# A change to a kernel

A Trainium2 kernel in raw Bass. Each change is traced through the code before it is run; then its result is given, and at the end why.

## The inputs

From the reference program:

~~~python
D_MODEL = 1024
BATCH = 1
SEQ = 256
DEPTH = 2
CHUNK = 64
Q_BLOCK = 128
D_SSM = 512
SSM_GROUP = 16
N_GROUPS = D_SSM // SSM_GROUP
STATE = 64
N_HEADS = 8
HEAD_DIM = 64
D_ATTN = N_HEADS * HEAD_DIM
IDX_HEADS = 8
IDX_DIM = 32
TOPK_MAX = 256
IDX_SCALE = (IDX_HEADS ** -0.5) * (IDX_DIM ** -0.5)
ATTN_SCALE = HEAD_DIM ** -0.5
N_BUCKETS = 32
MAX_DIST = 128
D_FF = 2816
N_BRANCH = 2
IN_SIZES = (D_SSM, D_ATTN, D_ATTN, D_ATTN, IDX_HEADS * IDX_DIM, IDX_DIM, IDX_HEADS, D_MODEL, D_MODEL)
D_IN = sum(IN_SIZES)
ALPHA = (2 * DEPTH) ** 0.25
BETA = (8 * DEPTH) ** -0.25
LN_EPS = 1e-5
kernel_name = "hybrid_s5_dsa_macaron_deepnorm"
_drawn_inputs = setup_inputs
def setup_inputs(seed: int = 0) -> dict:
    key = jax.random.key(seed)
    ks = jax.random.split(key, 24)
    nrm = lambda k, shape, scale: jax.random.normal(k, shape, jnp.float32) * scale
    L_ = DEPTH
    lam_im0 = jnp.pi * jnp.arange(STATE, dtype=jnp.float32)
    return {
        "x": nrm(ks[0], (BATCH, SEQ, D_MODEL), 1.0),
        "ffn1_w_up": nrm(ks[1], (L_, D_MODEL, 2 * D_FF), D_MODEL ** -0.5),
        "ffn1_w_down": nrm(ks[2], (L_, D_FF, D_MODEL), BETA * D_FF ** -0.5),
        "ln1_g": 1.0 + nrm(ks[3], (L_, D_MODEL), 0.02),
        "ln1_b": nrm(ks[4], (L_, D_MODEL), 0.02),
        "w_in": nrm(ks[5], (L_, D_MODEL, D_IN), D_MODEL ** -0.5),
        "ssm_lam_re": -0.5 + nrm(ks[6], (L_, N_GROUPS, STATE), 0.01),
        "ssm_lam_im": lam_im0 + nrm(ks[7], (L_, N_GROUPS, STATE), 0.01),
        "ssm_log_dt": jax.random.uniform(ks[8], (L_, N_GROUPS), jnp.float32,
                                         math.log(1e-3), math.log(1e-1)),
        "ssm_b_re": nrm(ks[9], (L_, N_GROUPS, STATE, SSM_GROUP), (2 * SSM_GROUP) ** -0.5),
        "ssm_b_im": nrm(ks[10], (L_, N_GROUPS, STATE, SSM_GROUP), (2 * SSM_GROUP) ** -0.5),
        "ssm_c_re": nrm(ks[11], (L_, N_GROUPS, SSM_GROUP, STATE), STATE ** -0.5),
        "ssm_c_im": nrm(ks[12], (L_, N_GROUPS, SSM_GROUP, STATE), STATE ** -0.5),
        "ssm_d": nrm(ks[13], (L_, D_SSM), 1.0),
        "ssm_w_glu": nrm(ks[14], (L_, D_SSM, D_SSM), D_SSM ** -0.5),
        "w_branch": nrm(ks[15], (L_, N_BRANCH, D_SSM, D_MODEL), BETA * D_SSM ** -0.5),
        "w_out": nrm(ks[16], (L_, D_MODEL, D_MODEL), BETA * D_MODEL ** -0.5),
        "ln2_g": 1.0 + nrm(ks[17], (L_, D_MODEL), 0.02),
        "ln2_b": nrm(ks[18], (L_, D_MODEL), 0.02),
        "ffn2_w_up": nrm(ks[19], (L_, D_MODEL, 2 * D_FF), D_MODEL ** -0.5),
        "ffn2_w_down": nrm(ks[20], (L_, D_FF, D_MODEL), BETA * D_FF ** -0.5),
        "ln3_g": 1.0 + nrm(ks[21], (L_, D_MODEL), 0.02),
        "ln3_b": nrm(ks[22], (L_, D_MODEL), 0.02),
        "rel_bias": nrm(ks[23], (N_BUCKETS, N_HEADS), 0.5),
    }
def setup_inputs(seed=0):
    import zlib
    import numpy as np
    out = dict(_drawn_inputs(seed))
    spreads = {}
    factors = {'ssm_lam_re': 64.0,
     'ssm_lam_im': 64.0,
     'ssm_log_dt': 64.0,
     'ssm_b_re': 64.0,
     'ssm_b_im': 64.0,
     'ssm_c_re': 64.0,
     'ssm_c_im': 64.0,
     'ssm_w_glu': 3.725,
     'rel_bias': 4.518}
    for name, (base, spread) in spreads.items():
        noise = np.random.default_rng([zlib.crc32(name.encode()), seed]).standard_normal(out[name].shape)
        drawn = base * np.exp(spread * noise) if base else spread * noise
        out[name] = __import__('jax').numpy.asarray(drawn.astype(out[name].dtype))
    for name, factor in factors.items():
        out[name] = (out[name] * factor).astype(out[name].dtype)
    return out
~~~

## The kernel

This version passes the check below. Parts that the changes do not touch are left out, as marked.

~~~python
import math
from contextlib import ExitStack
import concourse.bass as bass
from concourse import mybir
F32 = mybir.dt.float32
F32R = mybir.dt.float32r
BF16 = mybir.dt.bfloat16
ALU = mybir.AluOpType
ACT = mybir.ActivationFunctionType
P = 128
SEQ = 256
D = 1024
# ... lines 13 to 15 left out
D_SSM = 512
SSM_GROUP = 16
N_GROUPS = D_SSM // SSM_GROUP
STATE = 64
N_HEADS = 8
# ... lines 21 to 37 left out
NJ = N_GROUPS // 2
NQ = D_SSM // P
# ... lines 40 to 45 left out
PROJ = [("u", 0, 512), ("idx", 2048, 296), ("q", 512, 512), ("k", 1024, 512), ("v", 1536, 512),
        ("gs", 2344, 512), ("gs", 2856, 512), ("ga", 3368, 512), ("ga", 3880, 512)]
NPROJ = len(PROJ)
PROJ_Q = 4 * NPROJ
BRANCH_Q = D_ATTN // P
GLU_Q = D_SSM // P // 2
OUT_Q = KT
MIX_Q = PROJ_Q + 2 * BRANCH_Q + GLU_Q + OUT_Q
MIX0 = FFN_Q
FFN2_0 = MIX0 + MIX_Q
LAYER_Q = FFN2_0 + FFN_Q
GLU0 = MIX0 + PROJ_Q
BRA0 = GLU0 + GLU_Q
BRS0 = BRA0 + BRANCH_Q
OUT0 = BRS0 + BRANCH_Q
PEEL = 3
LOOP_I = (NC_UP - PEEL) // 2
OLD_C = 2
TURN_H = {0: 0, 2: 1}
PAIR_IN = [(2, 0, 0), (2, 0, 3)]
TURN_AT = [(1, 1, 1), (2, 0, 1)]
TURNED = {2: 0, 3: 6}
IDX_AT = [(2, 1, 1), (2, 1, 3), (3, 0, 2)]
OUT_AT = [(5, 1, 1), (6, 0, 1), (7, 1, 1), (8, 0, 1)]
# ... lines 70 to 76 stand in the diff
END_K = 5
END_PIECES = [(0, 512), (512, 1024)]
START = 1
COMBOS = N_HEADS * NT
N_PAIRS = N_HEADS // 2
IDX_BATCH = [(0, range(0, 8)), (1, range(0, 4)), (1, range(4, 8))]
KEYS = [P, SEQ]
NEG_FILL = -1e30
TAKEN = -3e38
INV_2PI = 1.0 / (2 * math.pi)
MAGIC = 1.5 * 2 ** 23
TWO_PI_PARTS = [6.28125, 0.0019340515136718750, 1.2556659146e-06]
def build(nc, A, out):
    sem = nc.alloc_semaphore
    def sb(name, shape, dt=F32):
        return nc.alloc_sbuf_tensor(name, shape, dt)
    raw = sb("raw", [P, RAW, QW])
    ring_at = (nc.sbuf_base + 31) // 32 * 32
    whi = sb("whi", [P, RING, QW], F32R)
    wlo = sb("wlo", [P, RING, QW], F32R)
    x = sb("x", [P, NT, D])
    x_hl = sb("x_hl", [P, KT, 2, SEQ], F32R)
    xh, xl = x_hl[:, :, 0, :], x_hl[:, :, 1, :]
    tab_at = (nc.sbuf_base + 31) // 32 * 32
    tab_c = sb("tab_c", [P, NJ, HALF])
    tab_s = sb("tab_s", [P, NJ, HALF])
    y_hl = nc.alloc_sbuf_tensor_at("y_hl", [P, 2, NQ, SEQ], F32R, offset=tab_at)
    ys_hl = nc.alloc_sbuf_tensor_at("ys_hl", [P, 2, NQ, SEQ], F32R, offset=tab_at + 4 * NJ * HALF)
    y_h, y_l, ys_h, ys_l = y_hl[:, 0], y_hl[:, 1], ys_hl[:, 0], ys_hl[:, 1]
    b_t = sb("b_t", [P, NQ, 4, P])
    c_t = sb("c_t", [P, 4, NJ, 32])
    k0_t = sb("k0_t", [P, NQ, P])
# ... lines 109 to 118 left out
    small = sb("small", [P, 24, NJ])
    d_col = sb("d_col", [P, NQ])
# ... lines 121 to 145 left out
    b_raw = place("b_raw", [P, 2, NJ, 32])
    at_t = place("at_t", [P, 2, NQ, P])
    tmp = place("tmp", [P, P])
    params = place("params", [P, 3, NJ])
# ... lines 150 to 155 left out
    u_t = place("u_t", [P, NQ, SEQ])
# ... lines 157 to 182 left out
    glu = place("glu", [P, NQ, SEQ])
    ps = nc.alloc_psum_tensor("ps", [P, 8, 512], F32)
    bias_rows = nc.dram_tensor("bias_rows", (N_HEADS, 512), F32, kind="Internal").ap()
    a_rows = nc.dram_tensor("a_rows", (2 * NJ, P), F32, kind="Internal").ap()
# ... lines 187 to 190 left out
    S = {}
    for name in ("first_landed first_hi first_lo hi_done split_done pe_used rest_done ident_landed const_landed affine_landed const_ready tok_ready "
                 "xt_done xh_done x_ready up_done silu_done h_ready ht_done hh_done h_split acc_done "
                 "var_ready rstd_ready dve_chain pool_chain out_done bias_built bias_stored "
                 "tab_ready gate_low up_low gate_sum gate_silu up_sum up_h par_landed b_landed c_landed d_landed lam_ready "
                 "angle_ready sincos_ready a_ready at_done at_read a_stored a_landed bc_landed bt_ready ct_ready cg_ready k0_done k0_ready ca_ready "
                 "proj_done proj_read pt_done pt_read bu_done bu_read decay_ready scan_done states_ready y_used "
                 "idx_done relu_done weighted idx_added mask_ready mask_set s_done neg_max_ready exp_done prt_done prt_read "
                 "pv_done inv_ready prob_ready yah_done ya_split bra_read y_sum gelu_done yh_done y_split gm_done "
                 "tanh_done glu_ready ysh_done ys_split brs_done bra_done merged_ready mt_done mh_done m_split").split():
        S[name] = sem(name)
# ... lines 202 to 204 left out
    BU, PV, TB, YB = 2, 3, 5, 6
    TP = [5, 3]
    PT = 6
    def tok(i):
        return slice(i * P, (i + 1) * P)
# ... lines 210 to 230 left out
    def by_tokens(f, c):
        return OLD_C * f + c
    def by_features(f, c):
        return (NC_UP - OLD_C) * f + c - OLD_C
    def halves(b, g):
        banks = slice(UP_BANKS[b][g], UP_BANKS[b][g] + 2)
# ... lines 237 to 267 left out
    with block:
        @block.sync
        def _(sp):
            def load(passed, s, pairs):
                if s >= RAW:
                    sp.wait_ge(S["split_done"], used(s - RAW + 1) + passed)
                for dst, src in pairs:
                    sp.dma_start(dst, src).then_inc(raw_landed[s % RAW], 16)
# ... lines 276 to 283 left out
            def load_affine(l, dst, names):
                for j, name in enumerate(names):
                    sp.dma_start(dst[:, j, :], A[name][bass.ds(l, 1), :].partition_broadcast(P)
# ... lines 287 to 324 left out
            for l in range(DEPTH):
# ... lines 326 to 329 left out
                for c, (_, col, w) in enumerate(PROJ):
                    for q in range(4):
                        s = tile(l, c) + q
                        load(0, s, [(rows(s, w)[:, kk, :], w_in[l, :, 2 * q + kk, col:col + w])
# ... lines 334 to 344 left out
                sp.wait_ge(S["ya_split"], N_PAIRS * (l + 1))
                load_affine(l, affine_mix, ("ln2_g", "ln2_b"))
                ffn(l, 2, 3 * l + 2, mix(l, FFN2_0))
            for half in range(2):
                cols = slice(512 * half, 512 * half + 512)
# ... lines 350 to 356 left out
        def _(act):
# ... lines 358 to 371 left out
            def h_hi(f, c):
                act.wait_ge(S["ht_done"], by_tokens(f, c) + 1)
# ... lines 374 to 387 left out
            def feature_chunk(i, f, s, c, b):
# ... lines 389 to 397 left out
                nc.scalar.copy(hh[:, bass.ds(2 * c, 2), :], halves(b, 1)[0]).then_inc(S["hh_done"], 1)
# ... lines 399 to 402 left out
            def store_a(l):
                act.wait_ge(S["at_done"], l + 1)
                nc.scalar.copy(tmp[0:2 * NJ, :], ps[0:2 * NJ, 1, 0:P]).then_inc(S["at_read"], 1)
                act.wait_ge(S["at_read"], l + 1)
                act.dma_start(a_rows, tmp[0:2 * NJ, :]).then_inc(S["a_stored"], 16)
# ... lines 408 to 414 left out
            def ffn(f, s0, prep):
                for c in range(OLD_C):
# ... lines 417 to 419 left out
                h_hi(f, OLD_C - 1)
                for c in range(OLD_C, PEEL):
# ... lines 422 to 425 left out
                for k in range(HK - RING):
                    splits(s0 + UP_Q + RING + k, 1)
                    if prep is not None and k == TURN_A_AT:
                        store_a(prep)
            def proj_read(l, c, t):
                wait_proj(act, l, c, t)
                name, col, w = PROJ[c]
                src = ps[:, proj_bank(c, t), :]
                ins = None
                if name == "u":
                    ins = nc.scalar.copy(stg[:, c % 2, t, :], src)
                elif name == "idx":
                    nh = IDX_HEADS * IDX_DIM
                    nc.scalar.copy(stg[:, c % 2, t, 0:nh], src[:, 0:nh])
                    nc.scalar.copy(stg[:, c % 2, t, nh:nh + P].rearrange("p (r n) -> p r n", r=4),
                                   src[:, nh:nh + IDX_DIM].unsqueeze(1).to_broadcast([P, 4, IDX_DIM]))
                    ins = nc.scalar.mul(wi[:, t, :], src[:, nh + IDX_DIM:w], IDX_SCALE)
                elif name == "v":
                    ins = nc.scalar.copy(v_sb[:, t, :], src)
                else:
                    b, half = (0 if name == "gs" else 1), (c - 5) % 2
                    if half == 0:
                        act.wait_ge(S["states_ready"], NQ * l + 2 * b + t + 1)
                    ins = nc.scalar.activation(gates[:, t, b, half * 512:half * 512 + 512], src, ACT.Tanh,
                                               scale=0.5)
                ins.then_inc(S["proj_read"], 1)
            def turned_read(l, c):
                for b in range(2):
                    wait_proj(act, l, c, b)
                    src = ps[:, TURNED[c] + b, :].rearrange("p (m n) -> p m n", m=2)
                    if PROJ[c][0] == "q":
                        ins = nc.scalar.mul(q_t[:, 2 * b:2 * b + 2, :], src, ATTN_SCALE)
                    else:
                        ins = nc.scalar.copy(k_t[:, 2 * b:2 * b + 2, :], src)
                    ins.then_inc(S["proj_read"], 1)
            def pt_read(l, c):
                for t in range(NT):
                    act.wait_ge(S["pt_done"], 4 * l + 2 * c + t + 1)
                    src = ps[:, PT + t, :].rearrange("p (k n) -> p k n", k=4)
                    if c == 1:
                        nc.scalar.copy(qi_t[:, :, tok(t)], src[:, 0:2, :])
                        ins = nc.scalar.copy(ki_t[:, tok(t)], src[:, 2, :])
                    else:
                        ins = nc.scalar.copy(u_t[:, :, tok(t)], src)
                    ins.then_inc(S["pt_read"], 1)
            def bu_copy(l, half):
                act.wait_ge(S["bu_done"], 2 * l + half + 1)
                for q in (2 * half, 2 * half + 1):
                    at = (q % 2) * SEQ
                    src = ps[:, BU:BU + 4, at:at + SEQ].rearrange("p r (v n) -> p v r n", v=2)
                    nc.scalar.copy(turned_in(q), src).then_inc(S["bu_read"], 1)
# ... lines 477 to 489 left out
            def load_bias(l, hd):
                src = bass.AP(bias_rows.tensor, hd * 512 + 1, [[1, P], [1, 3 * P]])
# ... lines 492 to 496 left out
                act.dma_start(bias_g[:, hd % 2, :], src).then_inc(g_landed[hd % 2], 16)
            def exp_probs(l, p):
# ... lines 499 to 506 left out
                if p + 1 < N_PAIRS:
                    load_bias(l, 2 * p + 2)
                    load_bias(l, 2 * p + 3)
            def set_masks():
                for e in range(2):
                    ins = nc.scalar.copy(ps[:, score_bank(e), 0:3 * P], mask[:, :])
                ins.then_inc(S["mask_set"], 1)
            def prt_read(l, p):
                act.wait_ge(S["prt_done"], N_PAIRS * l + p + 1)
                if p > 0:
                    act.wait_ge(S["pv_done"], N_PAIRS * l + p)
                for e in range(2):
                    ins = nc.scalar.copy(prob_t[:, e, :, :],
                                         ps[:, TP[e], 0:3 * P].rearrange("p (k n) -> p k n", n=P))
                ins.then_inc(S["prt_read"], 1)
            def normalize(l, p):
                act.wait_ge(S["inv_ready"], N_PAIRS * l + p + 1)
# ... lines 524 to 529 left out
            def ya_hi(l, p):
                act.wait_ge(S["pv_done"], N_PAIRS * l + p + 1)
# ... lines 532 to 534 left out
            def mixer(l):
# ... lines 536 to 546 left out
                relu_read(l, 0)
                splits(s + 8, 2)
                relu_read(l, 1)
                turned_read(l, 2)
                splits(s + 10, 2)
                relu_read(l, 2)
                splits(s + 12)
                turned_read(l, 3)
                load_bias(l, 0)
                load_bias(l, 1)
                proj_read(l, 4, 0)
                splits(s + 16)
                proj_read(l, 4, 1)
                load_table(ACT.Exp)
                proj_read(l, 5, 0)
                splits(s + 20, 2)
                proj_read(l, 5, 1)
                def gelu(g):
                    cols = slice(2 * g, 2 * g + 2)
                    act.wait_ge(S["y_sum"], 2 * l + g + 1)
                    nc.scalar.activation(u_t[:, cols, :], u_t[:, cols, :], ACT.Gelu_apprx_tanh
                                         ).then_inc(S["gelu_done"], 1)
                    act.wait_ge(S["gelu_done"], 2 * l + g + 1)
# ... lines 570 to 576 stand in the diff
                    p, rest = divmod(j - SCORES_AT, 4)
                    if rest == 0 and 0 <= p < N_PAIRS:
                        exp_probs(l, p)
                    if rest == 1 and 1 <= p < N_PAIRS:
                        ya_hi(l, p - 1)
# ... lines 582 to 597 stand in the diff
                for g in range(2):
                    if g == 0:
                        act.wait_ge(S["gm_done"], l + 1)
                    else:
                        act.wait_ge(S["pe_used"], used(mix(l, GLU0 + GLU_Q)))
                    nc.scalar.activation(glu[:, 2 * g:2 * g + 2, :],
                                         ps[:, 6 + g, :].rearrange("p (k n) -> p k n", k=2), ACT.Tanh,
                                         scale=0.5).then_inc(S["tanh_done"], 1)
                for g in range(2):
                    act.wait_ge(S["glu_ready"], 2 * l + g + 1)
                    nc.scalar.mul(ys_h[:, 2 * g:2 * g + 2, :], glu[:, 2 * g:2 * g + 2, :], 0.5
                                  ).then_inc(S["ysh_done"], 1)
                splits(mix(l, GLU0 + RING), GLU_Q)
                splits(mix(l, BRA0 + RING), BRANCH_Q)
                def m_hi(t):
                    act.wait_ge(S["mt_done"], NT * l + t + 1)
                    nc.scalar.mul(xh[:, :, tok(t)], merged_view(t), 0.5).then_inc(S["mh_done"], 1)
                m_hi(0)
                splits(mix(l, BRS0 + RING))
                m_hi(1)
                transition(3 * l + 2, mix(l, FFN2_0))
            def columns_hi(i, half):
                act.wait_ge(xt_landed[2 * i + half], 16)
# ... lines 621 to 644 left out
        def _(pe):
# ... lines 646 to 660 left out
            def h_transpose(f, c):
# ... lines 662 to 666 left out
                ins.then_inc(S["ht_done"], 1)
# ... lines 668 to 688 left out
                    pe.wait_ge(S["h_split"], steps(f, c - 2) + 1)
# ... lines 690 to 705 left out
            def opening():
                def product(a, ring, q, k, t, start=False, stop=False):
# ... lines 708 to 712 left out
                product(xh, whi, 0, 0, 0, start=True)
                pe.wait_ge(S["x_ready"], part(0, 0, 0))
                product(xl, whi, 0, 0, 0)
                pe.wait_ge(S["first_lo"], 1)
                product(xh, wlo, 0, 0, 0)
                pe.wait_ge(S["hi_done"], 1)
                product(xh, whi, 0, 1, 0)
                product(xl, whi, 0, 1, 0)
                wait_split(0)
                product(xh, wlo, 0, 1, 0)
                pe.wait_ge(S["xh_done"], part(0, 1, 0))
                for k in range(2):
                    product(xh, whi, 0, k, 1, start=k == 0)
                    product(xh, wlo, 0, k, 1)
                pe.wait_ge(S["x_ready"], part(0, 1, 0))
                for k in range(2):
                    ins = product(xl, whi, 0, k, 1)
                ins.then_inc(S["pe_used"], 1)
                for q in range(1, 4):
                    for t in range(NT):
# ... lines 733 to 735 left out
                        for k in (2 * q, 2 * q + 1):
                            for a in (xh, xl):
                                product(a, whi, q, k, t)
                        if t == 0:
                            wait_split(q)
                        for k in (2 * q, 2 * q + 1):
                            ins = product(xh, wlo, q, k, t, stop=k == KT - 1)
# ... lines 743 to 760 left out
            def last_tiles(s, k0, n, t, ah, al):
                for half in range(2):
                    cols = slice(half * 512, half * 512 + 512)
# ... lines 764 to 775 left out
                        pe.wait_ge(S["h_split"], steps(f, k // 2) + 1)
                    wait_split(s + k)
                    wide_k(s + k, k, 0, ah, al, ACC[0], n - 1)
                pe.wait_ge(S["h_split"], steps(f, NC_UP - 1) + 1)
# ... lines 780 to 784 left out
                    if prep is not None:
                        pe.wait_ge(S["at_read"], prep + 1)
                        pe.wait_ge(S["k0_ready"], prep + 1)
                    x_transpose(stage, 0)
                    last_tiles(s, n - LAST_K, n, 1, ah, al)
                else:
                    end_tiles(s, n - END_K, n, ah, al)
            def end_tiles(s, k0, n, ah, al):
                def piece(bank, a, b, tiles, start=False):
                    at = a % 512 if bank else 0
                    for k in tiles:
                        ins = split_mm(ps[:, bank, at:at + b - a], ah[:, k, tok(1)], al[:, k, tok(1)],
                                       whi[:, (s + k) % RING, a:b], wlo[:, (s + k) % RING, a:b],
                                       start and k == tiles[0], k == n - 1)
                        if bank == 0 or b - a == 512 and k >= n - END_K and k < n - LAST_K and a == 512:
                            ins.then_inc(S["pe_used"], 1)
                    return ins
                piece(ACC[1], 0, 512, range(k0, n)).then_inc(S["acc_done"], 1)
                piece(ACC[1] + 1, 512, 1024, range(k0, n - LAST_K))
                piece(ACC[1] + 1, 512, 768, range(n - LAST_K, n)).then_inc(S["rest_done"], 1)
                piece(0, 768, 1024, range(n - LAST_K, n), True)
            def turn_a(l, f):
                pe.wait_ge(S["a_ready"], l + 1)
                pe.wait_ge(S["h_split"], steps(f, NC_UP - 1) + 1)
                nc.tensor.transpose(ps[:, 1, 0:P], tmp[:, :], ident[:, :]).then_inc(S["at_done"], 1)
            def direct_terms(l):
                pe.wait_ge(S["b_landed"], 16 * (l + 1))
                pe.wait_ge(S["cg_ready"], NQ * (l + 1))
                for q in range(NQ):
                    for v in range(2):
                        for r in range(4):
                            rows = slice(32 * r, 32 * r + 32)
                            ins = nc.tensor.matmul(ps[rows, 0, 32 * q:32 * q + 32], b_raw[:, v, 4 * q + r, :],
                                                   c_t[:, v, 4 * q + r, :], start=v == 0, stop=v == 1)
                ins.then_inc(S["k0_done"], 1)
            def ffn(f, stage, s0, following, prep):
                if f == 0:
                    opening()
                else:
                    first_chunks(f, s0, stage)
                for c in range(OLD_C, PEEL):
                    feature_chunk(0, f, s0 + 4 * c, c, c % 2, c == OLD_C)
                with pe.Fori(0, LOOP_I) as i:
                    for e in range(2):
                        feature_chunk(i, f, s0 + 4 * (PEEL + e), 2 * i + PEEL + e, (PEEL + e) % 2)
                s = s0 + UP_Q
                pe.wait_ge(S["h_split"], steps(f, NC_UP - 2) + 1)
                for k in range(HK - RING):
                    wait_split(s + k)
                    for t in range(NT):
                        ins = wide_k(s + k, k, t, hh, hl, ACC[t], HK - 1)
                    ins.then_inc(S["pe_used"], 1)
                    if prep is not None and k == TURN_A_AT:
                        turn_a(prep, f)
# ... lines 839 to 846 left out
                        ins = nc.tensor.transpose(ps[:, PT + t, k * P:k * P + P],
                                                  stg[:, c % 2, t, k * P:k * P + P], ident[:, :])
                    ins.then_inc(S["pt_done"], 1)
            def ssm_in(l, half):
                if half == 0:
                    pe.wait_ge(S["pt_read"], 4 * l + 2)
                    pe.wait_ge(S["bt_ready"], l + 1)
                    pe.wait_ge(S["proj_read"], 2 * NPROJ * l + 4)
                else:
                    pe.wait_ge(S["bu_read"], NQ * l + 2)
                for q in (2 * half, 2 * half + 1):
                    u = u_t[:, q, :].rearrange("p (c e) -> p c e", e=2)
                    for v in range(2):
                        at = (q % 2) * SEQ + v * HALF
                        for e in range(2):
                            for r in range(4):
                                rows = slice(32 * r, 32 * r + 32)
                                ins = nc.tensor.matmul(ps[:, BU + r, at:at + HALF],
                                                       b_t[rows, q, 2 + v if e == 0 else v, :], u[rows, :, e],
                                                       start=e == 0, stop=e == 1)
                ins.then_inc(S["bu_done"], 1)
            def ssm_out(l, q):
                pe.wait_ge(S["states_ready"], NQ * l + q + 1)
                if q == 0:
                    pe.wait_ge(S["proj_read"], 2 * NPROJ * l + 8)
                    pe.wait_ge(S["k0_ready"], l + 1)
                    pe.wait_ge(S["ca_ready"], NQ * (l + 1))
                cols = slice(q * HALF, (q + 1) * HALF)
                nc.tensor.matmul(ps[:, YB, cols], k0_t[:, q, :],
                                 u_t[:, q, :].rearrange("p (c e) -> p c e", e=2)[:, :, 0], start=True, stop=False)
                for e in range(2):
                    for v in range(2):
                        for r in range(4):
                            ins = nc.tensor.matmul(ps[32 * r:32 * r + 32, YB + e, cols],
                                                   c_t[:, (2 if e == 0 else 0) + v, 4 * q + r, :],
                                                   h_st[:, q % 2, v, r, e:e + HALF], start=e == 1 and v == 0,
                                                   stop=v == 1)
                ins.then_inc(S["y_used"], 1)
            def idx_scores(l, n):
                i, heads = IDX_BATCH[n]
                if n == 0:
                    pe.wait_ge(S["pt_read"], 4 * l + 4)
                    pe.wait_ge(S["bu_read"], NQ * (l + 1))
                else:
                    pe.wait_ge(S["relu_done"], len(IDX_BATCH) * l + n)
                for hd in heads:
                    rows = slice(32 * (hd % 4), 32 * (hd % 4) + 32)
                    at = hd // 4 * P if n == 0 else 0
                    ins = nc.tensor.matmul(ps[:, BU + hd % 4, at:at + KEYS[i]], qi_t[rows, hd // 4, tok(i)],
                                           ki_t[rows, 0:KEYS[i]], start=True, stop=True)
                ins.then_inc(S["idx_done"], 1)
            def att_scores(l, p):
                if p == 0:
                    pe.wait_ge(S["proj_read"], 2 * NPROJ * l + 8)
                    pe.wait_ge(S["mask_ready"], NT * (l + 1))
                else:
                    pe.wait_ge(S["mask_set"], (N_PAIRS - 1) * l + p)
# ... lines 904 to 907 left out
                for i in range(NT):
                    for e in range(2):
                        rows = slice(64 * e, 64 * e + 64)
# ... lines 911 to 914 left out
            def prob_transpose(l, p):
                pe.wait_ge(S["prob_ready"], N_PAIRS * l + p + 1)
                if p > 0:
                    pe.wait_ge(S["ya_split"], N_PAIRS * l + p)
# ... lines 919 to 923 left out
            def att_values(l, p):
                pe.wait_ge(S["prt_read"], N_PAIRS * l + p + 1)
                for k in range(NT):
                    for e in range(2):
                        hd, dims = 2 * p + e, slice(HEAD_DIM * e, HEAD_DIM * e + HEAD_DIM)
                        keys = slice((2 * p + e) * HEAD_DIM, (2 * p + e + 1) * HEAD_DIM)
# ... lines 930 to 932 left out
            def attention(l, j):
                p, last = divmod(j - SCORES_AT, 4)
                if last == 0 and 0 <= p < N_PAIRS:
                    att_scores(l, p)
                p, last = divmod(j - TRANSPOSE_AT, 4)
                if last == 0 and 0 <= p < N_PAIRS:
                    prob_transpose(l, p)
                p, last = divmod(j - VALUES_AT, 4)
                if j == LAST_VALUES_AT:
                    att_values(l, N_PAIRS - 1)
                if last == 0 and 0 <= p < N_PAIRS - 1:
# ... lines 944 to 996 left out
            def mixer(l):
# ... lines 998 to 1026 left out
                pe.wait_ge(S["ya_split"], N_PAIRS * (l + 1))
# ... lines 1028 to 1081 left out
        def _(dve):
# ... lines 1083 to 1099 left out
            def x_lo(stage, i, halves=range(2)):
                for half in halves:
                    k = slice(4 * half, 4 * half + 4)
# ... lines 1103 to 1105 left out
            def h_lo(f, c):
                dve.wait_ge(S["hh_done"], steps(f, c) + 1)
                k = slice(2 * c, 2 * c + 2)
# ... lines 1109 to 1121 left out
            def feature_chunk(i, f, s, c, b):
# ... lines 1123 to 1137 left out
                k = bass.ds(2 * c, 2)
                nc.vector.tensor_tensor(hl[:, k, :], halves(b, 1)[0], f32(hh[:, k, :]), ALU.subtract
                                        ).then_inc(S["h_split"], 1)
            def norm(n, s_end, i, aff, between=None):
                if n == 0:
                    dve.wait_ge(x_landed[i], 16)
                for j in range(2):
                    cols = slice(512 * j, 512 * j + 512)
# ... lines 1146 to 1160 left out
                for j in range(2):
                    cols = slice(512 * j, 512 * j + 512)
# ... lines 1163 to 1205 left out
            def negate_c(l):
                dve.wait_ge(S["c_landed"], 16 * (l + 1))
                nc.vector.tensor_scalar(c_t[:, 3, :, :], c_t[:, 3, :, :], -1.0, None, ALU.mult
                                        ).then_inc(S["ct_ready"], 1)
            def prepare_k0(l):
                dve.wait_ge(S["k0_done"], l + 1)
                for r in range(4):
                    rows = slice(32 * r, 32 * r + 32)
                    ins = nc.vector.tensor_copy(k0_t[rows, :, rows],
                                                ps[rows, 0, 0:P].rearrange("p (q n) -> p q n", q=NQ))
                ins.then_inc(S["k0_ready"], 1)
            def ffn(f, s0, prep):
                if prep is not None:
                    clamp(prep)
                for c in range(OLD_C):
                    token_chunk(f, s0 + 4 * c, c)
                h_lo(f, OLD_C - 1)
                for c in range(OLD_C, PEEL):
# ... lines 1224 to 1229 left out
                for k in range(HK - RING):
                    splits(s0 + UP_Q + RING + k, 1)
                    if prep is not None and k == READ_K0_AT:
                        prepare_k0(prep)
            def ssm_turn(l, q, first=None, second=None):
                dve.wait_ge(S["bu_read"], NQ * l + q + 1)
                if q == 0:
                    dve.wait_ge(S["tab_ready"], l + 1)
                if q >= 2:
                    dve.wait_ge(S["y_used"], NQ * l + q - 1)
                co = quarter(tab_c, q).unsqueeze(1).to_broadcast([P, 2, 4, HALF])
                si = quarter(tab_s, q).unsqueeze(1).to_broadcast([P, 2, 4, HALF])
# ... lines 1242 to 1250 left out
            def ssm_scan(l, q):
                dve.wait_ge(S["decay_ready"], NQ * l + q + 1)
# ... lines 1253 to 1282 left out
            def att_logits(l, p):
                dve.wait_ge(S["s_done"], N_PAIRS * l + p + 1)
                if p > 0:
                    dve.wait_ge(S["prt_done"], N_PAIRS * l + p)
                for e in range(2):
                    dve.wait_ge(g_landed[e], 16 * (N_PAIRS * l + p + 1))
                    for i in range(NT):
                        a, cols = NT * (2 * p + e) + i, slice(i * P, i * P + KEYS[i])
# ... lines 1291 to 1298 left out
            def invert(l, p):
                dve.wait_ge(S["exp_done"], N_PAIRS * l + p + 1)
                cols = slice(2 * NT * p, 2 * NT * p + 2 * NT)
                nc.vector.reciprocal(inv_sum[:, cols], row_sum[:, cols]).then_inc(S["inv_ready"], 1)
            def ya_lo(l, p):
                dve.wait_ge(S["yah_done"], N_PAIRS * l + p + 1)
                nc.vector.tensor_tensor(ya_l[:, p, :], ps[:, PV, 0:SEQ], f32(ya_h[:, p, :]), ALU.subtract
                                        ).then_inc(S["ya_split"], 1)
            def mixer(l):
# ... lines 1308 to 1331 left out
                for j in range(SLOTS):
                    p, rest = divmod(j - SCORES_AT, 4)
# ... lines 1334 to 1337 left out
                    if rest == 0 and 0 <= p < N_PAIRS:
# ... lines 1339 to 1362 left out
                    if j == 18:
                        dve.wait_ge(S["y_used"], NQ * (l + 1))
                        dve.wait_ge(S["d_landed"], 16 * (l + 1))
                        for q in range(NQ):
# ... lines 1367 to 1372 left out
                    if j == 19:
                        splits(s + 29, 1)
                        for g in range(2):
                            dve.wait_ge(S["yh_done"], 2 * l + g + 1)
                            k = slice(2 * g, 2 * g + 2)
# ... lines 1378 to 1386 left out
                for g in range(2):
                    dve.wait_ge(S["tanh_done"], 2 * l + g + 1)
                    k = slice(2 * g, 2 * g + 2)
# ... lines 1390 to 1392 left out
                for g in range(2):
                    dve.wait_ge(S["ysh_done"], 2 * l + g + 1)
                    k = slice(2 * g, 2 * g + 2)
# ... lines 1396 to 1429 left out
            def columns_lo(i, half):
                k = slice(4 * half, 4 * half + 4)
# ... lines 1432 to 1462 left out
        def _(pool):
# ... lines 1464 to 1483 left out
            def k(n, cols=NJ):
                return cst[:, n:n + 1].to_broadcast([P, cols])
# ... lines 1486 to 1490 left out
            def m(n):
                return small[:, n, :]
            def gather_bias():
                pool.wait_ge(S["const_landed"], 16)
                for b, a, e in BIAS_RUNS:
                    ins = nc.gpsimd.tensor_tensor(bias_sb[:, a:e], bias_tab[:, b:b + 1].to_broadcast([N_HEADS, e - a]),
                                                  cst[0:N_HEADS, 14:15].to_broadcast([N_HEADS, e - a]), ALU.mult)
# ... lines 1498 to 1500 left out
            def prepare(l):
# ... lines 1502 to 1504 left out
                if l > 0:
                    pool.wait_ge(S["x_ready"], part(3 * l - 1, NT - 1, 1))
                pool.dma_start(params[:, :, :], A["ssm_params"][l]).then_inc(S["par_landed"], 16)
                pool.dma_start(d_col[:, :], A["ssm_d_cols"][l]).then_inc(S["d_landed"], 16)
                pool.wait_ge(S["par_landed"], 16 * (l + 1))
                pool.wait_ge(S["lam_ready"], l + 1)
                lr, li, dt, zi, w1, w2 = m(0), m(1), m(2), m(3), m(8), m(9)
                op(dt, k(2), params[:, 2, :], ALU.pow)
                op(w1, lr, dt, ALU.mult)
                op(m(10), k(2), w1, ALU.pow)
                op(zi, params[:, 1, :], dt, ALU.mult)
                op(w1, zi, k(3), ALU.mult)
                op(w1, w1, k(4), ALU.add)
                op(w1, w1, k(5), ALU.add)
                for n in range(3):
                    op(w2, w1, k(6 + n), ALU.mult)
                    op(zi, zi, w2, ALU.add)
                op(m(4), zi, k(1), ALU.mult)
                op(m(5), m(4), k(12), ALU.add, S["angle_ready"])
                pool.dma_start(b_raw[:, :, :, :], A["ssm_b_rows"][l]).then_inc(S["b_landed"], 16)
                pool.dma_start(c_t[:, 2:4, :, :], A["ssm_c_rows"][l]).then_inc(S["c_landed"], 16)
                pool.dma_start(b_t[:, :, 0:2, :], A["ssm_b_cols"][l]).then_inc(S["bc_landed"], 16)
                if l == 0:
                    gather_bias()
                pool.wait_ge(S["sincos_ready"], l + 1)
                si, co, mag = m(6), m(7), m(10)
                product = tmp[:, :].rearrange("p (j n) -> p j n", j=4)
                def cmul(dr, di, ar_, ai_, br, bi, t, sign=1, done=None):
                    nc.gpsimd.tensor_tensor(dr, ar_, br, ALU.mult)
                    op(t, ai_, bi, ALU.mult)
                    op(dr, dr, t, ALU.subtract if sign == 1 else ALU.add)
                    nc.gpsimd.tensor_tensor(di, ar_, bi, ALU.mult)
                    op(t, ai_, br, ALU.mult)
                    op(di, di, t, ALU.add if sign == 1 else ALU.subtract, done)
                def col(n, js):
                    return m(n)[:, js].unsqueeze(2).to_broadcast([P, 4, 32])
                def square(dr, di, sr, si_):
                    op(w1, sr, sr, ALU.mult)
                    op(w2, si_, si_, ALU.mult)
                    op(m(20), sr, si_, ALU.mult)
                    op(dr, w1, w2, ALU.subtract)
                    op(di, m(20), k(13), ALU.mult)
                square(m(18), m(19), co, si)
                square(co, si, m(18), m(19))
                ar, ai = m(11), m(12)
                op(ar, mag, co, ALU.mult)
                op(ai, mag, si, ALU.mult)
                op(w1, lr, lr, ALU.mult)
                op(w2, params[:, 1, :], params[:, 1, :], ALU.mult)
                op(w1, w1, w2, ALU.add)
                op(m(13), w1, k(11), ALU.pow)
                op(m(15), ar, k(11), ALU.add)
                op(w1, m(15), lr, ALU.mult)
                op(w2, ai, params[:, 1, :], ALU.mult)
                op(w1, w1, w2, ALU.add)
                op(m(16), w1, m(13), ALU.mult)
                op(w1, ai, lr, ALU.mult)
                op(w2, m(15), params[:, 1, :], ALU.mult)
                op(w1, w1, w2, ALU.subtract)
                op(m(17), w1, m(13), ALU.mult)
                op(m(14), mag, mag, ALU.mult)
                square(m(18), m(19), co, si)
                op(tab_c[:, :, 0:1], k(14).unsqueeze(2), k(14).unsqueeze(2), ALU.mult)
                op(tab_s[:, :, 0:1], tab_c[:, :, 0:1], tab_c[:, :, 0:1], ALU.subtract)
                pool.wait_ge(S["ct_ready"], l + 1)
                for q in range(NQ):
                    js = slice(4 * q, 4 * q + 4)
                    cmul(c_t[:, 0, js, :], c_t[:, 1, js, :], col(16, js), col(17, js), c_t[:, 2, js, :],
                         c_t[:, 3, js, :], product, -1, S["cg_ready"])
                    pool.wait_ge(S["cg_ready"], NQ * l + q + 1)
                op(tmp[:, 0:NJ], ar, k(14), ALU.mult)
                op(tmp[:, NJ:2 * NJ], ai, k(14), ALU.mult, S["a_ready"])
                pool.wait_ge(S["ht_done"], OLD_C * (l + 1))
                now, then = (18, 19), (21, 22)
                n = 1
                while n < HALF:
                    step = min(NJ, 4 * P // n)
                    for j in range(0, NJ, step):
                        js = slice(j, j + step)
                        pr = m(now[0])[:, js].unsqueeze(2).to_broadcast([P, step, n])
                        pi = m(now[1])[:, js].unsqueeze(2).to_broadcast([P, step, n])
                        t = h[:, 1, :, :].rearrange("p t n -> p (t n)")[:, 0:step * n].rearrange(
                            "p (j n) -> p j n", j=step)
                        c0, s0 = tab_c[:, js, 0:n], tab_s[:, js, 0:n]
                        c1, s1 = tab_c[:, js, n:2 * n], tab_s[:, js, n:2 * n]
                        nc.gpsimd.tensor_tensor(c1, c0, pr, ALU.mult)
                        op(t, s0, pi, ALU.mult)
                        op(c1, c1, t, ALU.subtract)
                        nc.gpsimd.tensor_tensor(s1, c0, pi, ALU.mult)
                        op(t, s0, pr, ALU.mult)
                        op(s1, s1, t, ALU.add, S["tab_ready"] if 2 * n == HALF and j + step == NJ else None)
                    n *= 2
                    if n < HALF:
# ... lines 1598 to 1612 stand in the diff
                cmul(b_t[:, :, 2, :], b_t[:, :, 3, :], at_t[:, 0, :, :], at_t[:, 1, :, :], b_t[:, :, 0, :],
                     b_t[:, :, 1, :], t, 1, S["bt_ready"])
            def make_decay(l, q):
                if q >= 2:
                    pool.wait_ge(S["scan_done"], NQ * l + q - 1)
                a = m(14)[:, 4 * q:4 * q + 4].unsqueeze(2).to_broadcast([P, 4, HALF])
                one = cst[:, 14:15].unsqueeze(2).to_broadcast([P, 4, HALF])
                zero = spare[:, 2:3].to_broadcast([P, 4])
                op(decay[:, q % 2, :, :], a, one, ALU.mult)
                op(decay[:, q % 2, :, 0], zero, zero, ALU.mult, S["decay_ready"])
            def rotate_back(l, q):
                pool.wait_ge(S["scan_done"], NQ * l + q + 1)
                if q > 0:
                    pool.wait_ge(S["states_ready"], NQ * l + q)
                if q >= 2:
                    pool.wait_ge(S["y_used"], NQ * l + q - 1)
                co, si = quarter(tab_c, q), quarter(tab_s, q)
                g = turned_in(q)
                g_re, g_im = g[:, 0], g[:, 1]
                h_re, h_im = h_st[:, q % 2, 0, :, 1:], h_st[:, q % 2, 1, :, 1:]
                nc.gpsimd.tensor_tensor(h_re, co, g_re, ALU.mult)
                op(h_tmp[:, :, :], si, g_im, ALU.mult)
                op(h_re, h_re, h_tmp[:, :, :], ALU.subtract)
                nc.gpsimd.tensor_tensor(h_im, si, g_re, ALU.mult)
                op(h_tmp[:, :, :], co, g_im, ALU.mult)
                op(h_im, h_im, h_tmp[:, :, :], ALU.add, S["states_ready"])
            def states(l):
                pool.wait_ge(S["tok_ready"], ready(3 * l + 1))
                zero = spare[:, 2:3].to_broadcast([P, 16]).rearrange("p (b v r) -> p b v r", b=2, v=2)
                op(h_st[:, :, :, :, 0], zero, zero, ALU.mult)
                make_decay(l, 0)
                make_decay(l, 1)
                pool.wait_ge(S["split_done"], used(mix(l, MIX0 + RING + 16)))
                for q in range(NQ):
                    rotate_back(l, q)
                    if q + 2 < NQ:
                        make_decay(l, q + 2)
            prepare(0)
            for l in range(DEPTH):
                rstd_of(3 * l)
                states(l)
                rstd_of(3 * l + 1)
# ... lines 1655 to 1661 stand in the diff
    import numpy as np
    def states(name):
        return np.asarray(inputs[name]).reshape(DEPTH, NJ, 2, STATE).transpose(0, 2, 3, 1).reshape(DEPTH, P, NJ)
    def blocks(re, im):
        rows = np.zeros((DEPTH, 2, STATE, 2, NJ, 2, SSM_GROUP), np.float32)
        for v, name in enumerate((re, im)):
            a = np.asarray(inputs[name])
            a = a if name.startswith("ssm_b") else a.transpose(0, 1, 3, 2)
            a = a.reshape(DEPTH, NJ, 2, STATE, SSM_GROUP)
            for g in range(2):
                rows[:, g, :, v, :, g, :] = a[:, :, g].transpose(0, 2, 1, 3)
        return rows.reshape(DEPTH, P, 2, NJ, 2 * SSM_GROUP)
    def turned(rows):
        return rows.reshape(DEPTH, P, 2, NQ, 4, 32).transpose(0, 4, 5, 3, 2, 1).reshape(DEPTH, P, NQ, 2, P)
    b_rows = blocks("ssm_b_re", "ssm_b_im")
    log_dt = np.broadcast_to(np.asarray(inputs["ssm_log_dt"]).reshape(DEPTH, NJ, 2).transpose(0, 2, 1)[:, :, None, :],
                             (DEPTH, 2, STATE, NJ)).reshape(DEPTH, P, NJ)
    params = np.stack([states("ssm_lam_re"), states("ssm_lam_im"), log_dt], axis=2)
    d_cols = np.asarray(inputs["ssm_d"]).reshape(DEPTH, NQ, P).transpose(0, 2, 1)
    return {"ssm_params": params, "ssm_d_cols": d_cols, "ssm_b_rows": b_rows, "ssm_b_cols": turned(b_rows),
            "ssm_c_rows": blocks("ssm_c_re", "ssm_c_im")}
def bias_runs():
    import numpy as np
# ... lines 1685 to 1714 left out
~~~

## The check

Each version is built for the chip and then run in the instruction-level simulator with its race detector on. The run must end, and the outputs must be finite and agree with the reference within bounds. A version can fail by a data race, a semaphore race, a deadlock, NaN or inf, wrong values, a read of memory that it has not written, or a refusal by the build. The simulator fills memory that was never written with NaN and refuses most reads of bytes that still belong to an earlier tile.

## Change 1, to the kernel above

~~~diff
--- before.py
+++ after.py
@@ -70,7 +70,7 @@
 ATT_C = 6
 SCORES_AT, TRANSPOSE_AT, VALUES_AT = 3, 7, 8
 LAST_VALUES_AT = 22
-GATE_TILES = {1: 22, 2: 23, 8: 24, 13: 27, 16: 28, 17: 29, 18: 30, 20: 31, 21: 32, 22: 33, 23: 34}
+GATE_TILES = {1: 22, 4: 23, 8: 24, 13: 27, 16: 28, 17: 29, 19: 30, 20: 31, 21: 32, 22: 33, 23: 34}
 READ_AT = {4: (6, 0), 8: (6, 1), 12: (7, 0), 17: (7, 1), 20: (8, 0), 23: (8, 1)}
 SLOTS = 8 * (NPROJ - ATT_C)
 LAST_K = 3
@@ -570,7 +570,7 @@
                     nc.scalar.copy(y_h[:, cols, :], u_t[:, cols, :]).then_inc(S["yh_done"], 1)
                 for j in range(SLOTS):
                     p, rest = divmod(j - TRANSPOSE_AT, 4)
-                    if rest == 0 and 0 <= p < N_PAIRS:
+                    if rest == 0 and 0 <= p < N_PAIRS - 1:
                         prt_read(l, p)
                     if j == 11:
                         splits(s + 25, 2)
@@ -582,16 +582,19 @@
                     if j == LAST_VALUES_AT:
                         ya_hi(l, N_PAIRS - 1)
                     if rest == 1 and 0 <= p < N_PAIRS:
+                        if p == 0:
+                            set_masks()
                         normalize(l, p)
-                        if p + 1 < N_PAIRS:
+                        if 0 < p < N_PAIRS - 1:
                             set_masks()
-                        else:
+                        if p + 1 == N_PAIRS:
                             load_table(ACT.Gelu_apprx_tanh)
                     if j in READ_AT:
                         proj_read(l, *READ_AT[j])
                     if j in GATE_TILES:
                         splits(s + GATE_TILES[j], 1)
                     if j == 18:
+                        prt_read(l, N_PAIRS - 1)
                         gelu(0)
                         gelu(1)
                 splits(s + 35, 1)
@@ -1598,15 +1601,16 @@
                         square(m(then[0]), m(then[1]), m(now[0]), m(now[1]))
                         now, then = then, now
                 pool.wait_ge(S["tab_ready"], l + 1)
-                pool.wait_ge(S["a_stored"], 16 * (l + 1))
-                for r in range(4):
-                    src = bass.AP(a_rows.tensor, r * P, [[0, 32], [NJ * P, 2], [4 * P, NQ], [1, P]])
-                    pool.dma_start(at_t[32 * r:32 * r + 32, :, :, :], src).then_inc(S["a_landed"], 16)
                 for q in range(NQ):
                     js = slice(4 * q, 4 * q + 4)
                     cmul(c_t[:, 2, js, :], c_t[:, 3, js, :], col(11, js), col(12, js), c_t[:, 0, js, :],
                          c_t[:, 1, js, :], product, -1, S["ca_ready"])
                     pool.wait_ge(S["ca_ready"], NQ * l + q + 1)
+                    if q == 0:
+                        pool.wait_ge(S["a_stored"], 16 * (l + 1))
+                        for r in range(4):
+                            src = bass.AP(a_rows.tensor, r * P, [[0, 32], [NJ * P, 2], [4 * P, NQ], [1, P]])
+                            pool.dma_start(at_t[32 * r:32 * r + 32, :, :, :], src).then_inc(S["a_landed"], 16)
                 pool.wait_ge(S["a_landed"], 64 * (l + 1))
                 pool.wait_ge(S["bc_landed"], 16 * (l + 1))
                 t = h[:, 1, :, :].rearrange("p t n -> p (t n)").rearrange("p (q n) -> p q n", q=NQ)
@@ -1655,7 +1659,7 @@
                 if l + 1 < DEPTH:
                     prepare(l + 1)
                 rstd_of(3 * l + 2)
-TURN_A_AT, READ_K0_AT = 2, 3
+TURN_A_AT, READ_K0_AT = 4, 5
 _INS = ["x", "ffn1_w_up", "ffn1_w_down", "ln1_g", "ln1_b", "w_in", "ssm_w_glu", "w_branch", "w_out",
         "ln2_g", "ln2_b", "ffn2_w_up", "ffn2_w_down", "ln3_g", "ln3_b"]
 def ssm_layout(inputs):
~~~

### Trace

1. The diff by hunks.
   - `GATE_TILES`: tile 23 moves from ACT slot 2 to slot 4, and tile 30 from slot 18 to slot 19 (rings `whi`/`wlo`, split semaphores).
   - ACT mixer loop: `prt_read` for pair 3 moves from slot 19 to the end of slot 18, ahead of `gelu` (banks `TP` = 5, 3; `prt_done`, `prt_read`).
   - ACT `set_masks` for pair 0 goes ahead of `normalize(l, 0)`; pairs 1 and 2 keep it after (score banks, `mask_set`).
   - Pool `prepare`: the wait on `a_stored` and the four DMAs into `at_t` move behind the first trip of the `ca_ready` loop (`c_t`, `product`, `at_t`, `a_rows`).
   - `TURN_A_AT, READ_K0_AT` go from 2, 3 to 4, 5 (`tmp`, bank 1, bank 0, `at_done`, `at_read`, `k0_done`).

2. `GATE_TILES`. The up loop advances 8 tiles per trip with static ring slots, and `proj_read` of (7, 0) at slot 12 precedes tile 27 at slot 13. Both fit `RING` = 8, so split s+23 fills ring tile 31, needed by PE in slot 11. An ACT split in slot 4 is in time for that. Split s+30 fills tile 38, beyond the 36 projection tiles. One question remains: does the DVE low split of s+23 stand before `att_logits(l, 0)` in its slot 3, while ACT slot 4 follows `exp_probs(l, 0)`? The DVE lines are left out, so no finding rests on it. For tile 30, DVE does s+29 in slot 19, after ACT slot 17, and the in-order s+30 comes later.

3. `prt_read(l, 3)` at slot 18. It waits on `prt_done` 4l+4, incremented by `prob_transpose(l, 3)` at PE slot 7+12 = 19, and on `pv_done` 4l+3 from `att_values(l, 2)` at PE slot 16. Can PE reach slot 19 while ACT stands here?
   - `prob_ready` for pair 3 follows `normalize(l, 3)`, with j-3 = 13, so ACT slot 16, already passed.
   - `ya_split` 4l+3 needs `ya_hi(l, 2)`, also ACT slot 16, then DVE `ya_lo(l, 2)`, whose slot is left out.
   - Ring tiles through 35 come from split s+27, ACT slot 13.
   - `READ_AT` frees (7, 1) at slot 17.
   DVE slot 19 waits on `yh_done`, which now follows this read. No printed PE wait before its slot 19 needs `gelu`. No cycle shows in printed lines. `prt_read` is still called four times per layer, in pair order.

4. `set_masks`. Pair 0 calls it before `normalize`, pairs 1 and 2 after, and pair 3 not at all: three calls, matching `(N_PAIRS - 1) * l + p` in `att_scores`. The early call at slot 4 loses the `inv_ready` wait. Is DVE still reading the scores? `exp_probs(l, 0)` in slot 3 precedes on the same ACT queue, and its input comes from `att_logits`. Its waits and its operand are left out, so the ordering cannot be completed from printed lines. `att_scores(l, 1)` still waits for `mask_set` 3l+1 before PE adds to the bank.

5. Pool `prepare`: list what went with the moved block. Before, `pool.wait_ge(S["a_stored"], 16 * (l + 1))` stood ahead of all four `cmul` calls. Now the first trip, q = 0, runs ahead of it. The scratch argument of that `cmul` is `product`, and the definition reads `product = tmp[:, :].rearrange("p (j n) -> p j n", j=4)`. So `op(t, ai_, bi, ALU.mult)` writes all 128 columns of `tmp` in all 128 partitions, twice in trip 0.

6. Who else holds `tmp` then? Pool itself placed the coefficients there: `op(tmp[:, 0:NJ], ar, ...)` and `op(tmp[:, NJ:2 * NJ], ai, ..., S["a_ready"])`, columns 0 to 15 and 16 to 31. PE consumes them in `turn_a`: it waits `a_ready` l+1, then `nc.tensor.transpose(ps[:, 1, 0:P], tmp[:, :], ident[:, :])`. ACT `store_a` waits `at_done`, writes `tmp[0:2 * NJ, :]` (32 rows), waits `at_read`, and issues `act.dma_start(a_rows, tmp[0:2 * NJ, :])`, incrementing `a_stored` by 16. From `a_ready` to `a_stored` = 16(l+1), `tmp` is being read by PE, written by ACT and read by a DMA.

7. Does another wait order trip 0 behind those? After `a_ready`, Pool waits `ht_done` at `OLD_C * (l + 1)`, 2 for l = 0, an early-chunk transpose count. It then runs the table doubling and waits `tab_ready`, which Pool increments itself. None depends on `at_done`, `at_read` or `a_stored`. PE reaches `turn_a` only in the down loop at k = 4, after `h_split` for chunk `NC_UP - 1`; the diff makes it later than k = 2. The long table loop may make the timing lucky, but it is no ordering edge.

8. Run it for l = 0. Pool sets `a_ready` = 1, passes `ht_done` ≥ 2, builds the tables, sees `tab_ready` ≥ 1, and writes `tmp` in `cmul` with q = 0. PE may transpose `tmp` before, during or after. If Pool comes first, bank 1 receives scratch products in place of `ar` and `ai`, and `a_rows`, `at_t` and `b_t` inherit them. Between the transpose and the DMA, the scratch overwrites ACT's 32 rows. The Trainium skill's architecture page says engines run in parallel and synchronize only through semaphores, and calls unsynchronized access to one memory a hazard. For l = 1 the count moves to 32 and the same gap appears.

9. The rest of that hunk. Trips 1 to 3 follow the wait, so their `tmp` writes are ordered. The `at_t` DMAs follow `a_stored`, so `a_rows` is written first, and `a_landed` 64(l+1) still counts four DMAs of 16. The `c_t` operands of trip 0 come from earlier `cg_ready` work, so only the scratch is at fault.

10. `TURN_A_AT` = 4 and `READ_K0_AT` = 5. With HK = 2816/128 = 22 and a ring of 8, the loops run k = 0..13, so both positions exist on PE, ACT and DVE. ACT and PE share `TURN_A_AT`, so `at_done` and `at_read` pair up as before; the PE call of `direct_terms` is left out.

11. Weighing. Steps 2 to 4 leave only questions on unprinted lines. Steps 5 to 8 give a fault on printed lines: the `tmp` scratch of the first `cmul` has no edge against PE's transpose, ACT's copy or the DMA read. A race detector should report this unordered pair even if the timing leaves the values right; wrong values would be the consequence. The forecast is a data race on `tmp` in `prepare`.

Verdict before the run: it fails with a data race (chance of passing: 4 in 100).

### Result

The version failed with a data race.

~~~text
RaceCondition: Single-core race (core 0)
READ(tmp_59) without proper synchronization with prior op WRITE(tmp_59) which is Pool instruction #217, but this READ is only synchronized with Pool instructions through #134.
Prior Instruction I-10284 :  PL TensorTensor out=[dt.float32@tmp_59_set:[[128, 128], [1, 128]]] in=[dt.float32@small_set+192:[[384, 128], [1, 4], [0, 32]], dt.float32@c_t_set:[[2048, 128], [1, 128]]] op=AluOpType.mult  update:S[pool_chain]++1
Current Instruction I-3501 :  PE Matmult wait:S[h_split]>=11 out=[dt.float32@ps_set+512:[[4096, 128], [1, 128]]] in=[dt.float32@ident_set:[[128, 128], [1, 128]], dt.float32@tmp_59_set:[[128, 128], [1, 128]]] start_tensor_calc=True stop_tensor_calc=True is_transpose=True tile_size=(128, 128) tile_position=(0, 0)  update:S[at_done]++1
~~~

## Trying a fix

Steps 5 to 8 found it: write I-10284, Pool #217, is a `product` multiply of the moved trip 0; read I-3501 is the PE transpose in `turn_a`, ordered only through Pool #134. The scratch must leave `tmp`; `h[:, 1]` already serves Pool before and after this loop.

~~~diff
--- before.py
+++ after.py
@@ -1605,5 +1605,7 @@
                     js = slice(4 * q, 4 * q + 4)
                     cmul(c_t[:, 2, js, :], c_t[:, 3, js, :], col(11, js), col(12, js), c_t[:, 0, js, :],
-                         c_t[:, 1, js, :], product, -1, S["ca_ready"])
+                         c_t[:, 1, js, :],
+                         h[:, 1, :, :].rearrange("p t n -> p (t n)")[:, 0:P].rearrange("p (j n) -> p j n", j=4),
+                         -1, S["ca_ready"])
                     pool.wait_ge(S["ca_ready"], NQ * l + q + 1)
                     if q == 0:
~~~

No trip of the `ca_ready` loop touches `tmp` any more, so the transpose, ACT's copy and the DMA keep it. `h[:, 1]` is free after the `ht_done` wait; `tab_ready` and `ca_ready` separate its uses, and the later `bt_ready` product uses it too. No count or space changes. The remaining risk is a hidden fault in the mixer: tile 23 against left-out DVE lines, or the early `set_masks`. A pass is likelier than not. Chance of passing: 77 in 100.

The patched version passed the check.

The run confirms that moving the scratch off `tmp` cures the fault, and it passed with the other hunks in place, though none was tested alone (the patched version was not run on a chip). The change keeps its early trip 0. Trips 1 to 3 leave `tmp` too, which the fault did not ask for. The `a_stored` wait back ahead of the loop would also mend it, but would take back the early trip 0. That `h[:, 1]` is free after the `ht_done` wait rests partly on left-out lines, the body of `h_transpose` among them; the printed table loop already writes it behind the same wait.

## Why change 1 failed

Before the change, `pool.wait_ge(S["a_stored"], 16 * (l + 1))` stood ahead of all four trips. `a_stored` follows `at_read`, which follows `at_done`, so that one wait covered the transpose, ACT's copy and the DMA read. The rule comes from the code and the message: a buffer must not be overwritten until its earlier readers and writers are ordered before the write. The Trainium skill's architecture page says engines synchronize only through semaphores, so a chip could transpose scratch products in place of `ar` and `ai` (not run).

The trace in hindsight. The forecast was right. Steps 5 to 7 decided it. Step 5 credits both scratch writes of trip 0 to one line: `op(t, ai_, bi, ALU.mult)` makes the first and `op(t, ai_, br, ALU.mult)` the second. The message names the second, since its `c_t` operand starts at offset 0; the count of two and the conclusion stand. Step 8 allowed either order; the message lists the Pool write as the prior operation. The ring arithmetic of steps 2, 3 and 10 rested on `RING` = 8 and on the meaning of `s`, both left out; step 4 rested on unprinted waits of `exp_probs`. The first run stopped at the race and settled none of those. The patched version keeps the moved splits, masks, `prt_read` and turn positions, and its pass shows that together they hold in the simulator; it does not show which left-out lines make them hold.

To carry over. When a wait is moved past some work, list every buffer that this work reads or writes, scratch views by their underlying tensor included, and check that each earlier access that conflicts with it is still ordered before it by some other edge.
